# A change to a kernel

A Trainium2 kernel in Tile. Each change is traced through the code before it is run; then its result is given, and at the end why.

## The inputs

From the reference program:

~~~python
D_MODEL = 1024
BATCH = 1
SEQ = 1024
DEPTH = 1
DEC_BATCH = 8
DEC_SEQ = 8
PAST_LEN = 8192
PAGE_SIZE = 128
D_MIX = D_MODEL
D_A = D_MIX // 2
D_B = D_MIX - D_A
HEAD_A = 128
H_A = D_A // HEAD_A
DK = HEAD_A
DV = HEAD_A
HEAD_B = 128
H_B = D_B // HEAD_B
CHUNK_A = 64
CHUNK_B = 128
D_IN = 4 * D_A + 3 * D_B
EPS = 1e-6
kernel_name = "hymba_hgrn2_chunkmlp_step"
_first_inputs = setup_inputs
_narrow_inputs = setup_inputs
_drawn_inputs = setup_inputs
def setup_inputs(seed: int = 0) -> dict:
    key = jax.random.key(seed)
    ks = jax.random.split(key, 14)
    f32 = jnp.float32
    x_prompt = jax.random.normal(ks[0], (BATCH, SEQ, D_MODEL), f32)
    x_sample = jax.random.normal(ks[1], (DEC_BATCH, DEC_SEQ, D_MODEL), f32)
    state_hgrn = 0.3 * jax.random.normal(ks[2], (DEPTH, DEC_BATCH, H_A, DK, DV), f32)
    norm_g = 1.0 + 0.02 * jax.random.normal(ks[3], (DEPTH, D_MODEL), f32)
    w_in = jax.random.normal(ks[4], (DEPTH, D_MODEL, D_IN), f32) * D_MODEL ** -0.5
    lb_logits = 0.5 * jax.random.normal(ks[5], (DEPTH + 1, D_A), f32)
    hgrn_norm_g = 1.0 + 0.02 * jax.random.normal(ks[6], (DEPTH, D_A), f32)
    sgu_ln_g = 1.0 + 0.02 * jax.random.normal(ks[7], (DEPTH, D_B), f32)
    sgu_ln_b = 0.02 * jax.random.normal(ks[8], (DEPTH, D_B), f32)
    w_s = jax.random.normal(ks[9], (DEPTH, H_B, CHUNK_B, CHUNK_B), f32) * CHUNK_B ** -0.5
    b_s = 1.0 + 0.1 * jax.random.normal(ks[10], (DEPTH, H_B, CHUNK_B), f32)
    w_out = jax.random.normal(ks[11], (DEPTH, D_MIX, D_MODEL), f32) * D_MIX ** -0.5
    final_norm_g = 1.0 + 0.02 * jax.random.normal(ks[12], (D_MODEL,), f32)
    return {"x_prompt": x_prompt, "x_sample": x_sample, "state_hgrn": state_hgrn,
            "norm_g": norm_g, "w_in": w_in, "lb_logits": lb_logits,
            "hgrn_norm_g": hgrn_norm_g, "sgu_ln_g": sgu_ln_g, "sgu_ln_b": sgu_ln_b,
            "w_s": w_s, "b_s": b_s, "w_out": w_out, "final_norm_g": final_norm_g}
def setup_inputs(seed=0):
    import zlib
    import numpy as np
    out = dict(_first_inputs(seed))
    spreads = {}
    factors = {}
    for name, (base, spread) in spreads.items():
        noise = np.random.default_rng([zlib.crc32(name.encode()), seed]).standard_normal(out[name].shape)
        drawn = base * np.exp(spread * noise) if base else spread * noise
        out[name] = __import__('jax').numpy.asarray(drawn.astype(out[name].dtype))
    for name, factor in factors.items():
        out[name] = (out[name] * factor).astype(out[name].dtype)
    return out
def setup_inputs(seed=0):
    out = dict(_narrow_inputs(seed))
    wider = {'hgrn_norm_g': 8.4, 'sgu_ln_g': 3.18, 'sgu_ln_b': 3.33, 'final_norm_g': 3.25}
    for name, times in wider.items():
        mean = out[name].mean()
        out[name] = (mean + times * (out[name] - mean)).astype(out[name].dtype)
    return out
def setup_inputs(seed=0):
    import zlib
    import numpy as np
    out = dict(_drawn_inputs(seed))
    spreads = {}
    factors = {}
    for name, (base, spread) in spreads.items():
        noise = np.random.default_rng([zlib.crc32(name.encode()), seed]).standard_normal(out[name].shape)
        drawn = base * np.exp(spread * noise) if base else spread * noise
        out[name] = __import__('jax').numpy.asarray(drawn.astype(out[name].dtype))
    for name, factor in factors.items():
        out[name] = (out[name] * factor).astype(out[name].dtype)
    return out
~~~

## The kernel

This version passes the check below. Parts that the changes do not touch are left out, as marked.

~~~python
from collections import deque
from contextlib import ExitStack
import numpy as np
import concourse.bass as bass
import concourse.tile as tile
from concourse import mybir
from concourse._compat import with_exitstack
F32 = mybir.dt.float32
F32R = mybir.dt.float32r
AF = mybir.ActivationFunctionType
ALU = mybir.AluOpType
AX = mybir.AxisListType
PSUM = bass.MemoryType.PSUM
P = 128
D = 1024
KD = 8
SEQ = 1024
NB = 8
NS = 64
T = SEQ + NS
NH = 4
NT = 9
EPS = 1e-6
HALVES = (slice(0, 512), slice(512, 1024))
SPLIT = 4
GELU_C = 0.044715
GELU_S = 2.0 * 0.7978845608028654 * GELU_C
GROUPS = ((0, 384, 3), (384, 768, 3), (768, 1088, 2))
Q_COL, F_COL, I_COL, ZA_COL, U_COL, V_COL, ZB_COL = (512 * j for j in range(7))
def build_consts():
    parts, cols, at = [], {}, 0
    def put(name, a):
        nonlocal at
        full = np.zeros((P, a.shape[1]), np.float32)
        full[: a.shape[0]] = a
        parts.append(full)
        cols[name] = (at, at + a.shape[1])
        at += a.shape[1]
    s = np.arange(P)[:, None]
    sl = s % 32
    def versions(block, sub, t):
        n = block // sub
        out = []
        for b in range(32 // block):
            for gap in range(1, n):
                for j in range(gap, n):
                    for r in range(sub):
                        out.append((b * block + j * sub + r, b * n + j - gap))
        return out
    def level(block, sub):
        ls = versions(block, sub, None)
        return np.concatenate([(sl // sub == blk) for _, blk in ls], axis=1)
# ... lines 53 to 55 left out
    for gap in (1, 2, 3):
        for b in range(8):
            for r in range(gap, 4):
                m1.append(sl == 4 * b + r - gap)
    m1 = np.concatenate([diag] + m1, axis=1)
    half = np.concatenate([(sl < 16)] * 16, axis=1)
    put("mask", np.concatenate([m1, level(16, 4), half], axis=1))
    m4 = np.concatenate([(sl // 4 == 2 * b) for b in range(4) for _ in range(4)], axis=1)
    put("mask_s", np.concatenate([m1, m4], axis=1))
    put("blk", (s // 32 == np.arange(P)[None, :] // 32))
    put("triu", (np.arange(P)[None, :] >= s))
    put("seq", (s // 8 == np.arange(8)[None, :]))
    put("seq2", (s % 64 // 8 == np.arange(8)[None, :]))
    put("four", np.broadcast_to((np.arange(P)[None, :] // 32 == np.arange(P)[None, :] % 32 // 8), (P, P)))
    put("rep", (np.arange(64)[None, :] % 8 == s)[:8])
    return np.concatenate(parts, axis=1), cols
CONSTS, CCOL = build_consts()
@with_exitstack
def trunk(ctx, tc, x_prompt, x_sample, state, w_in, ln_g, ln_b, b_s, w_out, final_g, xt_prompt, xt_sample, gcols, cols12,
          wst_s, consts, y_prompt, y_sample, st_prompt, st_sample, vc_prompt, vc_sample):
    nc = tc.nc
    V, S, G, PE = nc.vector, nc.scalar, nc.gpsimd, nc.tensor
    GATE, BLK, LOW = V, G, V
    mmul = PE.matmul
    xp = x_prompt[0]
    xs = x_sample.rearrange("b t d -> (b t) d")
    yp = y_prompt[0]
    ys = y_sample.rearrange("b t d -> (b t) d")
    win = w_in[0]
    wout = w_out[0]
    tiles = [(i * P, P) for i in range(8)] + [(SEQ, NS)]
    ctx.enter_context(tc.manual_schedule(engines={mybir.EngineType.PE}))
    keep = ctx.enter_context(tc.tile_pool(name="keep", bufs=1))
    wst = ctx.enter_context(tc.tile_pool(name="wst", bufs=2))
    we = ctx.enter_context(tc.tile_pool(name="we", bufs=3, side="right"))
    hpool = tc.alloc_tile_pool(name="hpool", bufs=1, side="right")
    psm = ctx.enter_context(tc.tile_pool(name="psm", bufs=3, space=PSUM))
    pss = ctx.enter_context(tc.tile_pool(name="pss", bufs=1, space=PSUM))
    psx = ctx.enter_context(tc.tile_pool(name="psx", bufs=3, space=PSUM))
    def bank(pool, name):
        return pool.tile([P, 512], F32, tag=pool.name, name=name)
    def mult(o, a, b, eng=V):
        eng.tensor_tensor(o, a, b, op=ALU.mult)
    idt = keep.tile([P, P], F32, name="idt")
    cst = keep.tile([P, CONSTS.shape[1] - P], F32, name="cst")
    def const(name):
        a, b = CCOL[name]
        return cst[:, a - P:b - P]
    half_c = keep.tile([P, 8], F32, name="half_c")
    euler = keep.tile([P, 8], F32, name="euler")
    vm = keep.tile([P, 8, 9 * P], F32, name="vm")
    vis = keep.tile([P, 512], F32, name="vis")
    hT = hpool.tile([P, 2, KD, T], F32R, name="hT")
    col12 = keep.tile([P, 12], F32, name="col12")
    lb = keep.tile([P, NH], F32, name="lb")
    lb1 = keep.tile([P, NH], F32, name="lb1")
    qs = keep.tile([P, 8, 80], F32, name="qs")
    fs = keep.tile([P, NH, NS], F32, name="fs")
    ks = keep.tile([P, NH, NS], F32, name="ks")
    zs = keep.tile([P, NH, NS], F32, name="zs")
    wtm = tc.alloc_tile_pool(name="wtm", bufs=8, reuse_waits="tile")
    px = tc.alloc_tile_pool(name="px", bufs=1, reuse_waits="tile")
    hs = wtm.tile([P, KD, 2, NS], F32R, tag="hs", bufs=1, name="hs")
    ones = vm[:, 4, 7 * P:8 * P]
    RAW = (0, 1, 8)
    xcols, xrows, rms = {}, {}, {}
    def scratch(b):
        return vm[:, 4:8, 256 * b:256 * b + 256].rearrange("p h (j t) -> p h j t", j=2)
    def load_cols(i, k0=0, k1=KD, by=nc.sync, place=None):
        n = tiles[i][1]
        if place is not None:
            xcols[i] = at = scratch(place)
            src = (xt_prompt[i] if i < 8 else xt_sample).rearrange("p (h j) t -> p h j t", j=2)
            for h in range(4):
                by.dma_start(at[:, h, :, :n], src[:, h])
            return
        if i not in xcols:
            xcols[i] = px.tile([P, KD, P], F32, tag="xc", bufs=3, name=f"xc{i}")
        by.dma_start(xcols[i][:, k0:k1, :n], (xt_prompt[i] if i < 8 else xt_sample)[:, k0:k1])
    xcols[8] = vm[:, 4:8, 6 * P:7 * P].rearrange("p h (j t) -> p h j t", j=2)
    def load_sample(k0, k1):
        nc.sync.dma_start(vm[:, 4 + k0 // 2:4 + k1 // 2, 6 * P:7 * P],
                          xt_sample[:, k0:k1].rearrange("p (h j) t -> p h (j t)", j=2))
    def col(i, k):
        xc = xcols[i]
        return xc[:, k // 2, k % 2] if len(xc.shape) == 4 else xc[:, k]
    def load_rows(i, place=None):
        t0, n = tiles[i]
        src = xp[t0:t0 + n] if i < 8 else xs
        if place is None:
            xrows[i] = px.tile([P, D], F32, tag="xt", bufs=2, name=f"xt{i}")
        else:
            xrows[i] = vm[:, 0:4, 256 * place:256 * place + 256]
            src = src.rearrange("t (h c) -> t h c", h=4)
        nc.sync.dma_start(xrows[i][:n], src)
        if i == 8:
            nc.sync.dma_start(xrows[i][NS:], src)
    def rsqrt_mean(out, ss, n_cols, count, rows=P):
        G.tensor_scalar(out, ss, 1.0 / count, EPS, op0=ALU.mult, op1=ALU.add)
        G.tensor_tensor(out, out, half_c[:rows, :n_cols], op=ALU.pow)
    gcol = keep.tile([P, KD], F32, name="gcol")
    nc.scalar.dma_start(gcol, gcols)
    warm = px.tile([P, D], F32, tag="xs", bufs=2, name="warm")[:, :P]
    V.memset(warm, 0.0)
# ... lines 160 to 163 left out
    def warm_up(times):
        for _ in range(times):
            mmul(wps[:, :P], lhsT=warm, rhs=warm, start=True, stop=True)
    warm_up(10)
    def raw_parts(i, k):
        t0, n = tiles[i]
        return [hT[:, j, k, t0:t0 + n] if i < 8 else hs[:, k, j] for j in range(2)]
    def raw_high(i, k, eng=None):
        hi, n = raw_parts(i, k)[0], tiles[i][1]
        if eng:
            eng.tensor_scalar(hi, col(i, k)[:, :n], gcol[:, k:k + 1], None, op0=ALU.mult)
            return
        S.activation(hi, col(i, k)[:, :n], AF.Copy, scale=gcol[:, k:k + 1])
    def raw_low(i, k):
        hi, lo = raw_parts(i, k)
        V.scalar_tensor_tensor(lo, col(i, k)[:, :tiles[i][1]], gcol[:, k:k + 1], hi.bitcast(F32), op0=ALU.mult, op1=ALU.subtract)
    def rms_x(i):
        n = P
        ss = px.tile([P, 1], F32, name=f"ss{i}")
        x = xrows.pop(i)[:n]
        S.activation(x, x, AF.Square, accum_out=ss[:n])
        rsqrt_mean(ss[:n], ss[:n], 1, D, n)
        rms[i] = ss
        yield
    spread = {}
    def diag_x(i):
        n = tiles[i][1]
        dg = vm[:, 5 + len(spread) % 3, 7 * P:7 * P + n]
        G.tensor_scalar(dg[:n], idt[:n, :n], rms[i][:n], None, op0=ALU.mult)
        spread[i] = dg
    def spread_x(i):
        n = tiles[i][1]
        ps = bank(psx, f"rb{i}")[:, :n]
        mmul(ps, lhsT=ones[:n], rhs=spread[i][:n], start=True, stop=True)
        spread[i] = ps
    def norm_x(i):
        t0, n = tiles[i]
        ps = spread[i]
        xn = px.tile([P, KD, P], F32, tag="xs", bufs=2, name=f"xn{i}")[:, :, :n]
        hi, lo = (hT[:, j, :, t0:t0 + n] if i < 8 else hs[:, :, j] for j in range(2))
        for b in range(2):
            c = slice(4 * b, 4 * b + 4)
            for k in range(4 * b, 4 * b + 4):
                V.scalar_tensor_tensor(xn[:, k], col(i, k)[:, :n], gcol[:, k:k + 1], ps, op0=ALU.mult, op1=ALU.mult)
                yield
            S.activation(hi[:, c], xn[:, c], AF.Copy)
        for b in range(2):
            c = slice(4 * b, 4 * b + 4)
            V.tensor_tensor(lo[:, c], xn[:, c], hi[:, c].bitcast(F32), op=ALU.subtract)
            yield
        if i == 8:
            for j in range(2):
                nc.sync.dma_start(hT[:, j, :, t0:t0 + n].bitcast(F32), hs[:, :, j].bitcast(F32))
    wparts = {}
    def load_wtm(col, ks, place):
        st = place[0].tile([P, KD, P], F32, tag=place[1], name=f"wst{col}_{ks[0]}").rearrange("p k e -> p (k e)").rearrange(
            "p (j c) -> p j c", j=2)
        for k in ks:
            hi = wtm.tile([P, 512], F32R, tag="wth", name=f"wth{col}_{k}")
            lo = wtm.tile([P, 512], F32R, tag="wtl", name=f"wtl{col}_{k}")
            wparts[col, k] = (hi, lo, st[:, k % 2])
        return st
    def fetch_wtm(col, st, ks, by=nc.sync):
        src = win[ks[0] * P:(ks[-1] + 1) * P, col:col + 512].rearrange("(j p) c -> p j c", p=P)
        by.dma_start(st[:, ks[0] % 2:ks[0] % 2 + len(ks)], src)
    def high_wtm(col, k):
        hi, lo, st = wparts[col, k]
        S.activation(hi, st, AF.Copy)
    def low_wtm(col, k, eng):
        hi, lo, st = wparts[col, k]
        eng.tensor_tensor(lo, st, hi.bitcast(F32), op=ALU.subtract)
        wparts[col, k] = (hi, lo)
    def tm_part(ps, col, i, ks):
        t0, n = tiles[i]
        for k in ks:
            wh, wl = wparts[col, k]
            h, l = (hT[:, j, k, t0:t0 + n] if i < 8 else hs[:, k, j] for j in range(2))
            if i < 8:
                pairs = ((h, wh), (l, wh), (h, wl))
            else:
                pairs = ((hs[:, k].rearrange("p j t -> p (j t)"), wh), (h, wl))
            for p, (a, w) in enumerate(pairs):
                m = P if p == 0 else n
                mmul(ps[:m], lhsT=a, rhs=w, start=(k == 0 and p == 0), stop=(k == 7 and p == len(pairs) - 1),
                     skip_group_check=i == 8)
    def tm_group(col, i):
        ps = bank(psm, f"tm{col}_{i}")
        tm_part(ps, col, i, range(KD))
        return ps
    def folded(a, b, ps, scale=1.0):
        S.activation(a, ps, AF.Copy, scale=scale)
        nc.sync.dma_start(b[:NS], a[NS:])
        nc.sync.dma_start(b[NS:], a[:NS])
    fold = []
    def evac_i(i, ps):
        if i in RAW and i < 8:
            S.activation(vm[:, 0:4, i * P:i * P + P], ps.rearrange("p (h e) -> p h e", h=NH), AF.Copy, scale=rms[i])
        elif i < 8:
            S.activation(vm[:, 0:4, i * P:i * P + P], ps.rearrange("p (h e) -> p h e", h=NH), AF.Copy)
        else:
            t = px.tile([P, 2, 512], F32, tag="xs", bufs=2, name="ifold")
            folded(t[:, 0], t[:, 1], ps, rms[i])
            fold.append(lambda: V.tensor_tensor(vis, t[:, 0], t[:, 1], op=ALU.add))
    seq = [2, 3, 4, 5, 6, 7]
    places = [(we, "weh")] * 3 + [(we, "wel")] * 3
    s01 = load_wtm(I_COL, (0, 1), places[0])
    with tc.manual_schedule(engines={mybir.EngineType.Activation, mybir.EngineType.SP}):
        fetch_wtm(I_COL, s01, (0,))
        load_cols(0, 0, 2)
        load_cols(1, 0, 2, nc.scalar)
        fetch_wtm(I_COL, s01, (1,))
        load_sample(0, 4)
        load_cols(0, 2, 4)
        load_cols(1, 2, 4)
        fetch_wtm(I_COL, load_wtm(I_COL, (2, 3), places[1]), (2, 3))
        load_cols(0, 4, KD)
        load_cols(1, 4, KD)
        S.activation(lb, half_c[:, 0:NH], AF.Sigmoid)
        load_sample(4, KD)
        fetch_wtm(I_COL, load_wtm(I_COL, (4, 5), places[2]), (4, 5))
        nc.sync.dma_start(idt, consts[:, 0:P])
        fetch_wtm(I_COL, load_wtm(I_COL, (6, 7), places[3]), (6, 7))
        load_rows(2)
        load_cols(2)
        load_rows(0, place=2)
        load_rows(3)
        load_cols(3, place=1)
        load_rows(1, place=3)
        load_rows(8, place=1)
        nc.sync.dma_start(cst, consts[:, P:])
        nc.sync.dma_start(col12, cols12)
        load_rows(4)
        load_cols(4, place=2)
    ps0, ps1, ps8 = bank(psm, "tmi0"), bank(psm, "tmi1"), bank(psm, "tmi8")
    A = {mybir.EngineType.DVE, mybir.EngineType.Activation, mybir.EngineType.Pool}
    with tc.manual_schedule(engines=A):
        for k in range(KD):
            if k == 0:
                high_wtm(I_COL, k)
            raw_high(0, k)
            if k:
                high_wtm(I_COL, k)
            raw_high(8, k)
            raw_high(1, k, G)
            if k == 7:
                list(rms_x(2))
                diag_x(2)
                list(rms_x(0))
            raw_low(0, k)
            low_wtm(I_COL, k, V)
            raw_low(1, k)
            raw_low(8, k)
            tm_part(ps0, I_COL, 0, (k,))
            tm_part(ps1, I_COL, 1, (k,))
            if k == 7:
                spread_x(2)
            tm_part(ps8, I_COL, 8, (k,))
        list(norm_x(2))
        list(rms_x(3))
        diag_x(3)
        evac_i(0, ps0)
        list(rms_x(1))
        evac_i(1, ps1)
        list(rms_x(8))
        evac_i(8, ps8)
        makes = {2: (4,), 3: (5,), 4: (6,), 5: (7,)}
        diags = {2: (4, 0), 3: (5,), 4: (6, 1), 5: (7, 8)}
        spreads = {2: (3,), 3: (4, 0), 4: (5,), 5: (6, 1), 6: (7, 8)}
        evacs = {}
        cols = {2: (5, 0), 4: (6, 1), 5: (7, None)}
        redo = None
        for a, i in enumerate(seq):
            ps = bank(psx if i == 2 else psm, f"tmi{i}")
            tm_part(ps, I_COL, i, range(2))
            for j in spreads.get(i, ()):
                spread_x(j)
            tm_part(ps, I_COL, i, range(2, KD))
            if i in cols:
                load_cols(cols[i][0], place=cols[i][1])
            if {2: 5, 3: 6, 4: 7}.get(i):
                load_rows({2: 5, 3: 6, 4: 7}[i])
            new = spreads.get(i, ())
            for j in makes.get(i, ()):
                list(rms_x(j))
            for j in diags.get(i, ()):
                diag_x(j)
            if new:
                list(norm_x(new[0]))
            for j, p in evacs.pop(i, ()):
                evac_i(j, p)
            if redo is not None:
                list(redo)
                redo = None
            if new[1:]:
                redo = norm_x(new[1])
                for _ in range(4):
                    next(redo)
            if i == 3:
                fold.pop()()
            evacs[seq[a + 1] if a + 1 < len(seq) else None] = ((i, ps),)
        evac_i(*evacs[None][0])
    for b, place in enumerate((places[4], places[5], places[0], places[1])):
        fetch_wtm(V_COL, load_wtm(V_COL, (2 * b, 2 * b + 1), place), (2 * b, 2 * b + 1))
    for k in range(KD):
        high_wtm(V_COL, k)
        low_wtm(V_COL, k, G if k in (3, 6) else V)
    px.release()
    pv_ = tc.alloc_tile_pool(name="pv", bufs=1, reuse_waits="tile")
    bsB = pv_.tile([P, NH, P], F32, name="bsB")
    lnB = [pv_.tile([P, 512], F32, name=f"lnB{j}") for j in range(2)]
    WT = pv_.tile([P, NH, P], F32, name="WT")
    WTs = pv_.tile([NS, NH, NB, 8], F32, name="WTs")
    ws = pv_.tile([P, NH, P], F32, tag="va", bufs=2, name="ws")
    nc.scalar.dma_start(ws, wst_s)
    nc.scalar.dma_start(bsB, b_s[0].rearrange("h t -> (h t)").partition_broadcast(P).rearrange("p (h t) -> p h t", h=NH))
    nc.scalar.dma_start(lnB[0], ln_g[0].partition_broadcast(P))
    nc.scalar.dma_start(lnB[1], ln_b[0].partition_broadcast(P))
    def small_setup_1():
        l0, l1 = col12[:, 0:4], col12[:, 4:8]
        m = pv_.tile([P, NH], F32, name="lbm")
        e = pv_.tile([P, 2, NH], F32, name="lbe")
        V.tensor_tensor(m, l0, l1, op=ALU.max)
        V.tensor_tensor(e[:, 0], l0, m, op=ALU.subtract)
        V.tensor_tensor(e[:, 1], l1, m, op=ALU.subtract)
        ef = e.rearrange("p a b -> p (a b)")
        G.tensor_tensor(ef, euler, ef, op=ALU.pow)
        V.tensor_tensor(m, e[:, 0], e[:, 1], op=ALU.add)
        V.reciprocal(m, m)
        mult(lb, e[:, 0], m)
        V.tensor_scalar(lb1, lb, -1.0, 1.0, op0=ALU.mult, op1=ALU.add)
        mult(WT, ws, const("triu").unsqueeze(1).to_broadcast([P, NH, P]))
    def small_setup_2():
        ps = bank(psx, "psws")
        pv = ps[:NS, :32].rearrange("p (h t) -> p h t", h=NH)
        w8 = pv_.tile([8, NH, 8], F32, name="w8")
        V.tensor_copy(w8, WT[0:8, :, 0:8])
        mmul(ps[:NS, :32], lhsT=const("rep")[:8], rhs=w8.rearrange("p h t -> p (h t)"), start=True, stop=True)
        for h in range(NH):
            mult(WTs[:, h], pv[:, h].unsqueeze(1).to_broadcast([NS, NB, 8]),
                 const("seq")[:NS].unsqueeze(2).to_broadcast([NS, NB, 8]))
    vns = {}
    def evac_v(i, ps):
        n = tiles[i][1]
        if i == 8:
            fa, fb = (pv_.tile([P, 512], F32, name=f"vfold{j}") for j in range(2))
            folded(fa, fb, ps)
            src = fb[:n]
            V.tensor_tensor(src, fa[:n], fb[:n], op=ALU.add)
        else:
            src = ps[:n]
        a = pv_.tile([P, 512], F32, tag="va", bufs=2, name=f"va{i}")[:n]
        vn = pv_.tile([P, 512], F32, tag="vg", bufs=4, name=f"vg{i}")[:n]
        S.activation(a, src, AF.Square)
        V.scalar_tensor_tensor(a, a, 1.0 / GELU_C, src, op0=ALU.add, op1=ALU.mult)
        S.activation(a, a, AF.Sigmoid, scale=GELU_S)
        mult(vn, a, src)
        st = pv_.tile([P, 6], F32, tag="bst", bufs=2, name=f"bst{i}")[:n]
        mv = pv_.tile([P, 2], F32, tag="bmv", bufs=2, name=f"bmv{i}")[:n]
        rs = pv_.tile([P, 1], F32, tag="brs", bufs=2, name=f"brs{i}")[:n]
        V.bn_stats(st, vn)
        V.bn_aggr(mv, st)
        rsqrt_mean(rs, mv[:, 1:2], 1, 1.0, n)
        V.tensor_scalar(vn, vn, mv[:, 0:1], rs, op0=ALU.subtract, op1=ALU.mult)
        mult(vn, vn, lnB[0][:n])
        V.tensor_tensor(vn, vn, lnB[1][:n], op=ALU.add)
        if i == 7:
            nc.sync.dma_start(vc_prompt.rearrange("a b t h e -> (a b t) (h e)"), vn)
# ... lines 431 to 433 left out
    def mix(i):
        t0, n = tiles[i]
        vn = vns.pop(i)
        ps = bank(psx, f"mix{i}")
# ... lines 438 to 441 left out
        if i < 8:
            V.tensor_tensor(vm[:, 4:8, t0:t0 + n], pv, bsB, op=ALU.add)
        else:
            for h in range(NH):
                V.tensor_tensor(vm[:, 4 + h, t0:t0 + n].rearrange("p (b t) -> p b t", b=NB),
                                pv[:, h].rearrange("p (b t) -> p b t", b=NB),
                                bsB[:, h, 0:8].unsqueeze(1).to_broadcast([P, NB, 8]), op=ALU.add)
    order = []
    for h in range(NH):
# ... lines 451 to 453 left out
    col_of = {"f": F_COL, "q": Q_COL, "u": U_COL, "zb": ZB_COL, "za": ZA_COL}
    e_tiles = list(dict.fromkeys((kind, h) for kind, h, _ in order))
    wes = {}
    def load_we():
        if not e_tiles:
            return []
        kind, h = e_tiles.pop(0)
        col = col_of[kind] + P * h
        hi = we.tile([P, KD, P], F32R, tag="weh", name=f"weh{kind}{h}")
        lo = we.tile([P, KD, P], F32R, tag="wel", name=f"wel{kind}{h}")
        wes[kind, h] = (hi, lo)
        halves = []
        for b in range(2):
            st = wst.tile([P, 4, P], F32, tag="wst", name=f"wes{kind}{h}_{b}")
            nc.sync.dma_start(st, win[b * 512:(b + 1) * 512, col:col + P].rearrange("(k p) e -> p k e", p=P))
            halves.append((hi[:, 4 * b:4 * b + 4], lo[:, 4 * b:4 * b + 4], st))
        return halves
    def split_we(hi, lo, st, eng=G):
        S.activation(hi, st, AF.Copy)
        yield
        eng.tensor_tensor(lo, st, hi.bitcast(F32), op=ALU.subtract)
        yield
    def et_part(ps, kind, h, g, ks):
        a, b, _ = GROUPS[g]
        hi, lo = wes[kind, h]
        for k in ks:
            for p, (wt, j) in enumerate(((hi, 0), (hi, 1), (lo, 0))):
                mmul(ps[:, :b - a], lhsT=wt[:, k], rhs=hT[:, j, k, a:b], start=(k == 0 and p == 0), stop=(k == 7 and p == 2))
    def et_group(kind, h, g):
        ps = bank(psm, f"{kind}{h}_{g}")
        et_part(ps, kind, h, g, range(KD))
        return ps
    vseq = [2, 3, 8, 4, 5, 6, 7, 0, 1]
    mixes = {3: (2,), 4: (3,), 6: (4,), 7: (5,), 8: (8, 6), 9: (7,), 10: (0,), 11: (1,)}
    for a, i in enumerate(vseq):
        ps = tm_group(V_COL, i)
        if a in (0, 2):
            (small_setup_1, None, small_setup_2)[a]()
        for j in mixes.get(a, ()):
            mix(j)
        evac_v(i, ps)
        if a >= 7:
            for a in load_we():
                list(split_we(*a))
    for a in load_we():
        list(split_we(*a))
    first = []
    for a in range(3):
        first.append(et_group(*order[a]))
        mix(mixes[9 + a][0])
    pv_.release()
    wtm.release()
    pw = ctx.enter_context(tc.tile_pool(name="pw", bufs=1, reuse_waits="tile"))
    pe = ctx.enter_context(tc.tile_pool(name="pe", bufs=1, reuse_waits="tile"))
    ph = tc.alloc_tile_pool(name="ph", bufs=1, reuse_waits="tile")
    def sigmoid(ps, scale=1.0, src=None):
        n = ps.shape[1]
        sg = pe.tile([P, 384], F32, tag="sg", bufs=3, name="sg")[:, :n]
        S.activation(sg, ps if src is None else src, AF.Sigmoid, scale=scale)
        return sg
    units = {}
    born = deque()
    def evac_f(h, g, ps):
# ... lines 517 to 519 left out
        fk = ph.tile([P, 2, 384], F32, tag="fk", bufs=3, name=f"fk{h}_{g}")
        f, k = fk[:, 0, :n], fk[:, 1, :n]
        units[h, g] = (f, k)
        yield
        V.tensor_scalar(f, sg[:, :n], lb1[:, h:h + 1], lb[:, h:h + 1], op0=ALU.mult, op1=ALU.add)
        yield
        S.activation(k, f, AF.Copy, bias=1.0, scale=-1.0)
        if g == 2:
            V.tensor_scalar(fs[:, h], sg[:, n:], lb1[:, h:h + 1], lb[:, h:h + 1], op0=ALU.mult, op1=ALU.add)
            yield
            S.activation(ks[:, h], fs[:, h], AF.Copy, bias=1.0, scale=-1.0)
    def evac_q(h, g, ps):
# ... lines 532 to 534 left out
        qv = ph.tile([P, 12, 80], F32, tag="qv1", bufs=3, name=f"qv1_{h}_{g}")
        born.append(Unit(h, g, qv, *units.pop((h, g))))
        if (h, g) == (NH - 1, 2):
            born.append(Sample())
        yield
        by32 = lambda ap: ap.rearrange("p (b t) -> p b t", t=32)
        mult(qv[:, :n // 32, 0:32], by32(ps[:, :n]), by32(sg[:, :n]))
        yield
# ... lines 543 to 545 left out
    def evac_u(h, g, ps):
        a, b, _ = GROUPS[g]
        ps = ps[:, :b - a]
        x2 = pe.tile([P, 384], F32, tag="sg", bufs=3, name="x2")[:, :b - a]
        S.activation(x2, ps, AF.Square)
        yield
        V.scalar_tensor_tensor(x2, x2, 1.0 / GELU_C, ps, op0=ALU.add, op1=ALU.mult)
        yield
        sg = sigmoid(ps, GELU_S, x2)
# ... lines 555 to 558 left out
        yield
        m = vm[:, 4 + h, a:b]
        mult(m, m, sg, GATE)
        yield
    def evac_zb(h, g, ps):
        a, b, _ = GROUPS[g]
        ps = ps[:, :b - a]
        sg = sigmoid(ps)
        yield
        mult(sg, sg, ps)
        yield
        m = vm[:, 4 + h, a:b]
        mult(m, m, sg, GATE)
        yield
    gated, turned = {}, {}
    def evac_za(h, g, ps):
# ... lines 575 to 579 left out
        yield
        m = vm[:, h, a:a + n]
        if g == 2:
            mult(zs[:, h], sg[:, n:], ps[:, n:b - a])
# ... lines 584 to 586 left out
        if g == 2:
            gated[h] = True
            if h in turned:
                mult(vm[:, h, SEQ:T], vm[:, h, SEQ:T], zs[:, h])
                yield
    evac = {"f": evac_f, "q": evac_q, "u": evac_u, "zb": evac_zb, "za": evac_za}
    def level1(q1, f, k, k4, nblk):
        f4 = f.rearrange("p (b r) -> p b r", r=4)
        n4 = f4.shape[1]
        p2 = ph.tile([P, 192], F32, tag="p2", name="p2")[:, :2 * n4].rearrange("p (b r) -> p b r", r=2)
        a4 = ph.tile([P, 96], F32, tag="a4", name="a4")[:, :n4]
# ... lines 598 to 626 left out
    def level1_scores(d, pv, nc2):
        bc = lambda a, b, r: umask[:, a:b].rearrange("p (b r) -> p b r", r=r).unsqueeze(1).to_broadcast(
            [P, nc2, (b - a) // r, r])
        mult(d, pv[:, :, 0:32], mask[:, 0:32].unsqueeze(1).to_broadcast([P, nc2, 32]))
        yield
        d4 = d.rearrange("p c (b r) -> p c b r", r=4)
        for a, b, r in ((32, 56, 3), (56, 72, 2), (72, 80, 1)):
            V.copy_predicated(d4[:, :, :, 4 - r:4], bc(a, b, r), pv[:, :, a:b].rearrange("p c (b r) -> p c b r", r=r))
            yield
    states, plan = {}, {}
    class Unit:
        def __init__(self, h, g, qv, f, k):
            self.h, self.g, self.qv, self.f, self.k = h, g, qv, f, k
            self.t0, _, self.nch = GROUPS[g]
            self.n = 128 * self.nch
            self.c0 = self.t0 // P
            s = 3 * NH * h + 4 * g + 6
            self.window = (s - 4, s)
            self.todo, self.per = self.factors(), ((8, 4), (8, 4), (8, 4), (8, 4))
            for lag, stage in enumerate((self.scores, self.keys, self.updates, self.outputs, None, self.turn)):
                if stage:
                    plan.setdefault(s + lag, []).append(stage)
        def new(self, tag, cols, bufs=1):
            return ph.tile([P, cols], F32, tag=tag, bufs=bufs, name=f"{tag}_{self.h}_{self.g}")
        def factors(self):
# ... lines 652 to 656 left out
            q4 = new("qv4", 24 * 28).rearrange("p (b c) -> p b c", c=28)[:, :nb16]
            q4v = q4[:, :, 0:16].rearrange("p (b two) (m r) -> p b two m r", two=2, r=4)
            q4w = q4[:, :, 0:16].rearrange("p b (m r) -> p b m r", r=4)
            fw = self.f.rearrange("p (b m r) -> p b m r", m=4, r=4)
# ... lines 661 to 664 left out
            for r, src in enumerate(versions):
                for two in range(2):
                    mult(q4v[:, :, two, :, r], src[:, :, 4 * two:4 * two + 4, 0], fb[:, :, 4 * two:4 * two + 4, 0])
                    yield
            mult(a8, a4b[:, :, 0:4:2], a4b[:, :, 1:4:2])
# ... lines 670 to 719 left out
            a = a32.rearrange("p (c j) -> p c j", j=4)
            seg = lambda o: q32[:, :, o:o + 32]
            ab = lambda j: a[:, :, j:j + 1].to_broadcast([P, nch, 32])
            a64 = new("a64", 6)[:, :2 * nch].rearrange("p (c j) -> p c j", j=2)
            a96 = new("a96", 3)[:, :nch]
# ... lines 725 to 753 left out
        def scores(self):
            n, nch = self.n, self.nch
            q4, q16, q32 = self.q4, self.q16, self.q32
            ps = pss.tile([P, 1024], F32, tag="pss", name=f"sc{self.h}_{self.g}")
            pv = ps[:, :256 * nch].rearrange("p (c x) -> p c x", c=nch)
            for c in range(nch):
                o = lambda j, lo, hi: pv[32 * j:32 * j + 32, c, lo:hi]
                w = lambda k, j: k[:, 128 * c + 32 * j:128 * c + 32 * j + 32]
                for j in range(4):
                    mmul(o(j, 0, 80), lhsT=w(self.k, j), rhs=self.qv[:, 4 * c + j], start=True, stop=True)
# ... lines 764 to 775 left out
            d = ph.tile([P, 3, 32], F32, tag="d", bufs=2, name=f"d{self.h}_{self.g}")[:, :nch]
# ... lines 777 to 802 left out
        def updates(self):
            h, g, nch = self.h, self.g, self.nch
            ps = bank(psx, f"u{h}_{g}")
            for c in range(nch):
                mmul(ps[:, c * P:c * P + P], lhsT=self.kt[:, c * P:c * P + P], rhs=vm[:, h, (self.c0 + c) * P:(self.c0 + c + 1) * P],
                     start=True, stop=True)
            yield
            sn = ph.tile([P, 3, P], F32, tag="S", bufs=2, name=f"S{h}_{g}")
            prev = states.get(h)
            self.s_in = [prev]
            for c in range(nch):
# ... lines 814 to 816 left out
                else:
                    V.scalar_tensor_tensor(sn[:, c], prev, self.a128[:, c:c + 1], u, op0=ALU.mult, op1=ALU.add)
                prev = sn[:, c]
                self.s_in.append(prev)
                yield
            states[h] = prev
            if g == 2:
                nc.sync.dma_start(st_prompt[0, 0, h], prev)
        def outputs(self):
            h, g, n, nch = self.h, self.g, self.n, self.nch
            ps = bank(psx, f"o{h}_{g}")
            for c in range(nch):
                o = ps[:, c * P:c * P + P]
                s0 = self.s_in[c]
                mmul(o, lhsT=self.st[:, c].rearrange("p j t -> p (j t)"), rhs=vm[:, h, (self.c0 + c) * P:(self.c0 + c + 1) * P],
                     start=True, stop=s0 is None)
                if s0 is not None:
# ... lines 834 to 847 left out
        def turn(self):
            h, n = self.h, self.n
            ps = bank(psx, f"ot{h}_{self.g}")
            for c in range(self.nch):
                PE.transpose(ps[:, c * P:c * P + P], self.on[:, c * P:c * P + P], idt)
            yield
            S.activation(vm[:, h, self.t0:self.t0 + n], ps[:, :n], AF.Copy, scale=col12[:, 8 + h:9 + h])
            yield
    class Sample:
        def __init__(self):
            s = 3 * NH * (NH - 1) + 4 * 2 + 6 + 3
            self.window = (s - 3, s)
            self.todo, self.per = self.factors(), ((8, 4), (8, 4), (8, 4))
            plan.setdefault(s, []).append(self.scores)
            for j in range(6):
                plan.setdefault(s + 1 + j, []).append(lambda j=j: self.step(j))
        def new(self, tag, cols, bufs=1, dtype=F32):
            return ph.tile([P, cols], dtype, tag=tag, bufs=bufs, name=f"s_{tag}")
        def factors(self):
# ... lines 867 to 897 left out
            vh = new("k16", 512, dtype=F32R)
            S.activation(vh, vis, AF.Copy)
            V.tensor_tensor(vh[NS:], vis[NS:], vh[NS:].bitcast(F32), op=ALU.subtract)
            yield
            self.vh = vh
            yield from self.queries(0)
            yield from self.values(0)
        def scores(self):
            both = pss.tile([P, 1024], F32, tag="pss", name="s_sc")
            pv = both[:, :192].rearrange("p (c x) -> p c x", c=2)
            self.po = both[:, 512:]
            for p in range(2):
                w = lambda k, j: k[:, 128 * p + 32 * j:128 * p + 32 * j + 32]
                for j in range(4):
                    mmul(pv[32 * j:32 * j + 32, p, 0:80], lhsT=w(self.k, j), rhs=qs[:, 4 * p + j], start=True, stop=True)
# ... lines 913 to 924 left out
            d = ph.tile([P, 3, 32], F32, tag="d", bufs=2, name="s_d")[:, :2]
# ... lines 926 to 931 left out
            mult(self.st, d.unsqueeze(2).to_broadcast([P, 2, 4, 32]), blk.unsqueeze(1).to_broadcast([P, 2, 4, 32]), BLK)
            V.tensor_tensor(kl[:NS], ps[:NS], kh[:NS].bitcast(F32), op=ALU.subtract)
            yield
            self.kh, self.kl = kh, kl
        def load(self, p):
            for hh in range(2):
                for x in range(2):
                    tag, bufs, n = ("qv1", 3, 960) if hh == 0 else ("ring", 4, 512)
                    if (p, hh, x) == (1, 0, 1):
                        tag, bufs, n = "on", 1, 512
                    s0 = ph.tile([P, n], F32, tag=tag, bufs=bufs, name=f"s0_{p}{hh}{x}")[:, :512].rearrange(
                        "p (b v) -> p b v", b=4)
                    nc.sync.dma_start(s0, state[0, 4 * x:4 * x + 4, 2 * p + hh].rearrange("b k v -> k b v"))
                    self.s0[2 * p + hh, x] = s0
        def queries(self, p):
            qm = ph.tile([P, 672], F32, tag="qv32", name=f"qm_{p}")[:, :512].rearrange("p (j b t) -> p j b t", j=4, b=4)
            four = const("four").rearrange("p (b t) -> p b t", b=4)
            for j in range(4):
                mult(qm[:, j], self.q8[:, 128 * p + 32 * j:128 * p + 32 * j + 32].unsqueeze(1).to_broadcast([P, 4, 32]), four, BLK)
                yield
            self.qm[p] = qm
        def values(self, h):
            for x in range(2):
                vb = ph.tile([P, 4, P], F32R, tag="fk", bufs=3, name=f"vb_{h}_{x}")
                mult(vb, self.vh[:, h * P:h * P + P].bitcast(F32).unsqueeze(1).to_broadcast([P, 4, P]),
                     const("seq2")[:, 4 * x:4 * x + 4].unsqueeze(2).to_broadcast([P, 4, P]))
                self.vb[h, x] = vb
                yield
        def step(self, j):
            after = []
            if j in (0, 3):
                self.rows(j // 3)
            if j in (1, 2, 3, 4):
                after.append(self.state(j - 1))
                next(after[-1])
            if j == 5:
                after.append(self.turn())
                next(after[-1])
            yield
            if j == 4:
                after.append(self.outputs())
            for a in after:
                yield from a
            if j == 1:
# ... lines 976 to 979 left out
        def rows(self, p):
            po, qm = self.po[:, p * P:p * P + P], self.qm[p]
            for j in range(4):
                h = 2 * p + j // 2
                mmul(po[32 * j:32 * j + 32], lhsT=self.st[:, p, j], rhs=vis[:, h * P:h * P + P], start=True, stop=False)
            for b in range(4):
                for j in range(4):
                    mmul(po[32 * j:32 * j + 32], lhsT=qm[:, j, b], rhs=self.s0[2 * p + j // 2, j % 2][:, b], start=False,
                         stop=b == 3)
        def state(self, h):
            pus = []
            for x in range(2):
# ... lines 992 to 994 left out
                mmul(pu, lhsT=self.kl[:, h * P:h * P + P], rhs=vf, start=False, stop=True)
                pus.append(pu)
            yield
            for x, pu in enumerate(pus):
                four = slice(4 * x, 4 * x + 4)
                s0 = self.s0[h, x]
                for b in range(4):
                    V.scalar_tensor_tensor(s0[:, b], s0[:, b], self.a8[:, NB * h + 4 * x + b:NB * h + 4 * x + b + 1],
                                           pu[:, b * P:b * P + P], op0=ALU.mult, op1=ALU.add)
                    yield
                nc.sync.dma_start(st_sample[0, four, h].rearrange("b k v -> k b v"), s0)
        def outputs(self):
            on = self.new("k32", 256)
            ss = self.new("oss", 3, 2)[:, :2]
            for p in range(2):
                S.activation(on[:, p * P:p * P + P], self.po[:, p * P:p * P + P], AF.Square, accum_out=ss[:, p:p + 1])
            rsqrt_mean(ss, ss, 2, P)
            yield
            for p in range(2):
                S.activation(on[:, p * P:p * P + P], self.po[:, p * P:p * P + P], AF.Copy, scale=ss[:, p:p + 1])
            self.on = on
            yield
        def turn(self):
# ... lines 1018 to 1021 left out
            for h in range(NH):
                o, g = ps[:, h * NS:h * NS + NS], col12[:, 8 + h:9 + h]
                turned[h] = True
                if h in gated:
                    V.scalar_tensor_tensor(vm[:, h, SEQ:T], o, g, zs[:, h], op0=ALU.mult, op1=ALU.mult)
                else:
                    V.tensor_scalar(vm[:, h, SEQ:T], o, g, None, op0=ALU.mult)
                yield
    def round_robin(threads):
        threads = [t for t in threads if t is not None]
        while threads:
            for t in list(threads):
                try:
                    next(t)
                except StopIteration:
                    threads.remove(t)
    def share(unit, n):
        for _ in range(n):
            try:
                next(unit.todo)
            except StopIteration:
                unit.todo = None
                return
            yield
    def quota(m, part):
        while born and (m >= born[0].window[1] or born[0].todo is None):
            assert born[0].todo is None
            born.popleft()
        if not born or m < born[0].window[0]:
            return None
        unit = born[0]
        if part == 1 and m == unit.window[1] - 1:
            return share(unit, 999)
        return share(unit, unit.per[m - unit.window[0]][part])
    wo = {}
    def load_wo(k, pool=None, stage=None):
        if k == 4:
            hi, lo = (pw.tile([P, D], F32R, name=f"wo{j}{k}") for j in range(2))
        elif k < 4 or k == 7:
            hi, lo = (pool.tile([P, D], F32R, name=f"wo{j}{k}") for j in range(2))
        else:
            hi, lo = (we.tile([P, KD, P], F32R, tag=t, name=f"{t}_o{k}").rearrange("p k e -> p (k e)") for t in ("weh", "wel"))
        wo[k] = (hi, lo)
        halves = []
        for b in range(2):
            c = slice(512 * b, 512 * b + 512)
            st = stage() if stage else wst.tile([P, 512], F32, tag="wst", name=f"wos{k}_{b}")
            nc.sync.dma_start(st, wout[k * P:(k + 1) * P, c])
            halves.append((hi[:, c], lo[:, c], st))
        return halves
    firsts = []
    def split_first():
        firsts.extend(we.tile([P, KD, P], F32R, tag=t, name=f"mf{t}").rearrange("p k e -> p (k e)").rearrange(
            "p (k t) -> p k t", k=4) for t in ("weh", "wel"))
        hi, lo = firsts
        for t in range(2):
            c = slice(t * P, t * P + P)
            S.activation(hi[:, :, c], vm[:, 4:8, c], AF.Copy)
            yield
            V.tensor_tensor(lo[:, :, c], vm[:, 4:8, c], hi[:, :, c].bitcast(F32), op=ALU.subtract)
            yield
    splits = deque()
    groups = list(first)
    B = {mybir.EngineType.DVE, mybir.EngineType.Activation, mybir.EngineType.Pool}
    with tc.manual_schedule(engines=B):
        for m in range(len(order) + 1):
            stages = [stage() for stage in plan.get(m, ())]
            if 3 <= m < len(order):
                kind, h, g = order[m]
                ps = bank(psm, f"{kind}{h}_{g}")
                groups.append(ps)
                et_part(ps, kind, h, g, range(SPLIT))
            for stage in stages:
                next(stage)
            if 3 <= m < len(order):
                et_part(ps, kind, h, g, range(SPLIT, KD))
            if m < len(order) and order[m][2] == 2:
                splits.extend((m + 1, a) for a in load_we())
            if m in (48, 53, 59):
                splits.extend((m + 1, a) for a in load_wo(4 + (48, 53, 59).index(m)))
            ready = []
            if m:
                kind, h, g = order[m - 1]
                ready.append(evac[kind](h, g, groups[m - 1]))
                next(ready[0])
            round_robin(ready + [quota(m, 0)])
            late = []
            if splits and splits[0][0] <= m:
                late.append(split_we(*splits.popleft()[1], LOW))
            if m == 57:
                late.append(split_first())
            round_robin(stages + [quota(m, 1)] + late)
    while born:
        assert born.popleft().todo is None
    while splits:
        list(split_we(*splits.popleft()[1], LOW))
    assert max(plan) <= len(order)
    ph.release()
    pc1 = ctx.enter_context(tc.tile_pool(name="pc1", bufs=1, reuse_waits="tile"))
    split = {}
    def split_wo(k, pool, stage=None):
        for a in load_wo(k, pool, stage):
            list(split_we(*a, V))
    def split_01():
        t = pc1.tile([P, 2, 8, P], F32R, tag="mhl", bufs=2, name="mhl01").rearrange("p j k t -> p j (k t)").rearrange(
            "p j (k t) -> p j k t", k=4)
        S.activation(t[:, 0], vm[:, 0:4, 0:2 * P], AF.Copy)
        V.tensor_tensor(t[:, 1], vm[:, 0:4, 0:2 * P], t[:, 0].bitcast(F32), op=ALU.subtract)
        for i in range(2):
            c = slice(i * P, i * P + P)
            split[i] = lambda j, k, c=c: t[:, j, k, c] if k < 4 else firsts[j][:, k - 4, c]
    def split_m(i):
        t0, n = tiles[i]
        t = pc1.tile([P, 2, 8, P], F32R, tag="mhl", bufs=2, name=f"mhl{i}")
# ... lines 1136 to 1148 left out
    pc = tc.alloc_tile_pool(name="pc", bufs=1, side="right", reuse_waits="tile")
    cseq = [0, 1, 2, 3, 8, 4, 5, 6, 7]
    xrs = {}
    def load_r(i):
        t0, n = tiles[i]
        xr = pc.tile([P, D], F32, tag="xr", bufs=2, name=f"xr{i}")
        nc.sync.dma_start(xr[:n], xp[t0:t0 + n] if i < 8 else xs)
        xrs[i] = xr
    split_01()
    for k in range(4):
        split_wo(k, pc, lambda: pc1.tile([P, 512], F32, tag="wos", bufs=6, name="wos"))
    load_r(0)
    fgB = pc.tile([P, D], F32, name="fgB")
# ... lines 1162 to 1177 left out
    def finish(i, parts):
        t0, n = tiles[i]
        xr = xrs.pop(i)
        r = pc.tile([P, D], F32, tag="r", bufs=2, name=f"r{i}")
        junk = pc.tile([P, 512], F32, tag="junk", bufs=2, name=f"junk{i}")
        ss = pc.tile([P, 4], F32, tag="fss", bufs=2, name=f"fss{i}")
        for j, (ps, c) in enumerate(parts):
            w = c.stop - c.start
            V.tensor_tensor(r[:n, c], ps[:n, :w], xr[:n, c], op=ALU.add)
            if i == 8:
                fa = pc.tile([P, 512], F32, tag="junk", bufs=2, name=f"cfa{j}")
# ... lines 1189 to 1202 left out
        for lo, hi, act in ((0, 320, False), (640, 1024, True), (320, 640, False)):
# ... lines 1204 to 1215 left out
    for some in (korder[:2], korder[2:3], korder[3:4], korder[4:]):
# ... lines 1217 to 1231 left out
_INS = ["x_prompt", "x_sample", "state_hgrn", "w_in", "sgu_ln_g", "sgu_ln_b", "b_s", "w_out", "final_norm_g"]
def laid_out(a):
    return {
        "xt_prompt": a["x_prompt"][0].reshape(8, P, KD, P).transpose(0, 3, 2, 1),
        "xt_sample": a["x_sample"].reshape(NS, KD, P).transpose(2, 1, 0),
        "gcols": a["norm_g"][0].reshape(KD, P).T,
        "cols12": np.concatenate([a["lb_logits"].reshape(8, P), a["hgrn_norm_g"].reshape(NH, P)]).T,
        "wst_s": a["w_s"][0].transpose(2, 0, 1),
        "consts": CONSTS,
    }
_OUTS = [(1, SEQ, D), (NB, 8, D), (1, 1, NH, P, P), (1, NB, NH, P, P), (1, 1, P, NH, P), (1, NB, 8, NH, P)]
def kernel(**inputs):
# ... lines 1244 to 1249 left out
    for name, a in given.items():
        a = np.ascontiguousarray(a)
        arrays[f"in_{name}"] = a
        args.append(nc.dram_tensor(f"in_{name}", a.shape, mybir.dt.from_np(a.dtype), kind="ExternalInput").ap())
    for i, shape in enumerate(_OUTS):
        args.append(nc.dram_tensor(f"out_{i}", shape, F32, kind="ExternalOutput").ap())
# ... lines 1256 to 1260 left out
~~~

## The check

Each version is built for the chip and then run in the instruction-level simulator with its race detector on. The run must end, and the outputs must be finite and agree with the reference within bounds. A version can fail by a data race, a semaphore race, a deadlock, NaN or inf, wrong values, a read of memory that it has not written, or a refusal by the build. The simulator fills memory that was never written with NaN and refuses most reads of bytes that still belong to an earlier tile. Tile gives a tile its slot at its first write; tiles of one tag take their slots in the order in which the code first writes them, while other ready work may be reordered; a deadlock over slots is found when the kernel is built.

## Change 1, to the kernel above

~~~diff
--- before.py
+++ after.py
@@ -201,16 +201,19 @@
         ps = spread[i]
         xn = px.tile([P, KD, P], F32, tag="xs", bufs=2, name=f"xn{i}")[:, :, :n]
         hi, lo = (hT[:, j, :, t0:t0 + n] if i < 8 else hs[:, :, j] for j in range(2))
-        for b in range(2):
-            c = slice(4 * b, 4 * b + 4)
-            for k in range(4 * b, 4 * b + 4):
-                V.scalar_tensor_tensor(xn[:, k], col(i, k)[:, :n], gcol[:, k:k + 1], ps, op0=ALU.mult, op1=ALU.mult)
+        half = (slice(0, 4), slice(4, 8))
+        def low(c):
+            V.tensor_tensor(lo[:, c], xn[:, c], hi[:, c].bitcast(F32), op=ALU.subtract)
+        for k in range(KD):
+            V.scalar_tensor_tensor(xn[:, k], col(i, k)[:, :n], gcol[:, k:k + 1], ps, op0=ALU.mult, op1=ALU.mult)
+            if k % 4 == 3:
+                S.activation(hi[:, half[k // 4]], xn[:, half[k // 4]], AF.Copy)
+            yield
+            if k == 5:
+                low(half[0])
                 yield
-            S.activation(hi[:, c], xn[:, c], AF.Copy)
-        for b in range(2):
-            c = slice(4 * b, 4 * b + 4)
-            V.tensor_tensor(lo[:, c], xn[:, c], hi[:, c].bitcast(F32), op=ALU.subtract)
-            yield
+        low(half[1])
+        yield
         if i == 8:
             for j in range(2):
                 nc.sync.dma_start(hT[:, j, :, t0:t0 + n].bitcast(F32), hs[:, :, j].bitcast(F32))
@@ -285,8 +288,8 @@
         fetch_wtm(I_COL, load_wtm(I_COL, (6, 7), places[3]), (6, 7))
         load_rows(2)
         load_cols(2)
+        load_rows(3)
         load_rows(0, place=2)
-        load_rows(3)
         load_cols(3, place=1)
         load_rows(1, place=3)
         load_rows(8, place=1)
@@ -308,28 +311,24 @@
             if k == 7:
                 list(rms_x(2))
                 diag_x(2)
-                list(rms_x(0))
+                list(rms_x(3))
+                diag_x(3)
             raw_low(0, k)
             low_wtm(I_COL, k, V)
             raw_low(1, k)
             raw_low(8, k)
+            if k == 7:
+                spread_x(2)
             tm_part(ps0, I_COL, 0, (k,))
             tm_part(ps1, I_COL, 1, (k,))
-            if k == 7:
-                spread_x(2)
             tm_part(ps8, I_COL, 8, (k,))
         list(norm_x(2))
-        list(rms_x(3))
-        diag_x(3)
+        list(rms_x(0))
         evac_i(0, ps0)
-        list(rms_x(1))
-        evac_i(1, ps1)
-        list(rms_x(8))
-        evac_i(8, ps8)
         makes = {2: (4,), 3: (5,), 4: (6,), 5: (7,)}
         diags = {2: (4, 0), 3: (5,), 4: (6, 1), 5: (7, 8)}
         spreads = {2: (3,), 3: (4, 0), 4: (5,), 5: (6, 1), 6: (7, 8)}
-        evacs = {}
+        evacs = {2: ((1, ps1),), 3: ((8, ps8),)}
         cols = {2: (5, 0), 4: (6, 1), 5: (7, None)}
         redo = None
         for a, i in enumerate(seq):
@@ -350,17 +349,20 @@
             if new:
                 list(norm_x(new[0]))
             for j, p in evacs.pop(i, ()):
+                if j in RAW:
+                    list(rms_x(j))
                 evac_i(j, p)
             if redo is not None:
                 list(redo)
                 redo = None
             if new[1:]:
                 redo = norm_x(new[1])
-                for _ in range(4):
+                for _ in range(5):
                     next(redo)
-            if i == 3:
+            if i == 5:
                 fold.pop()()
-            evacs[seq[a + 1] if a + 1 < len(seq) else None] = ((i, ps),)
+            after = seq[a + 1] if a + 1 < len(seq) else None
+            evacs[after] = evacs.get(after, ()) + ((i, ps),)
         evac_i(*evacs[None][0])
     for b, place in enumerate((places[4], places[5], places[0], places[1])):
         fetch_wtm(V_COL, load_wtm(V_COL, (2 * b, 2 * b + 1), place), (2 * b, 2 * b + 1))
~~~

### Trace

1. The diff, in order.
 - `norm_x`: the first `lo` subtract moves between k=5 and k=6; tiles xn (tag "xs"), hi and lo are unchanged. A full run now has 10 yields (8 for k, 1 after `low(half[0])`, 1 at the end), as before (8+2).
 - SP list: `load_rows(3)` (tag "xt") moves ahead of `load_rows(0, place=2)`.
 - k=7: `rms_x(3)`, `diag_x(3)` replace `rms_x(0)`; `spread_x(2)` (psx bank) moves before the last ps0/ps1 matmuls.
 - Before the loop: `rms_x(0)` stays ahead of `evac_i(0)`; the evacuations of ps1 and ps8 leave and enter `evacs` at 2 and 3.
 - In the loop: `rms_x(j)` for j in RAW before `evac_i`; redo is advanced 5 times instead of 4; `fold.pop()()` moves from i == 3 to i == 5; `evacs` entries are concatenated.

2. `norm_x` body. k=3 issues the Copy of half 0 after xn[:,3] is written, and k=7 the Copy of half 1. `low(half[0])` follows the first Copy in program order and `low(half[1])` the second, so each `hi` is written before it is read. For i == 8 both DMAs come after both subtracts. Five `next` calls cover k=0..4, leaving k=5..7, both `low` calls and the Copy of half 1 for the rest. The values are unchanged.

3. Row loads. "xt" has 2 slots: xt2, xt3, then xt4. `load_rows(4)` waits on the Square of `rms_x(2)`, which needs only xt2, loaded earlier on SP. xt3 is also loaded before that wait, so `rms_x(3)` at k=7 is fed. xt5 at i=2 needs xt3 or xt4 released, and `rms_x(3)` is now earlier. No cycle among the rows.

4. Do the diagonals clobber each other? Plane = 5 + len(spread)%3. Order 2, 3, 4, 0, 5, 6, 1, 7, 8 gives planes 5, 6, 7, 5, 6, 7, 5, 6, 7. `spread_x(2)` reads plane 5 before `diag_x(0)` rewrites it at i=2; `spread_x(3)` at i=2 reads plane 6 before `diag_x(5)` at i=3. The order of calls is the same as before, so planes match.

5. Is rms present where it is used? rms[0] is made before the loop, used by `evac_i(0)` and `diag_x(0)` (i=2). rms[1] is made at i=2 and used at i=4. rms[8] is made at i=3 and used by `evac_i(8)` there and by `diag_x(8)` at i=5. All present.

6. Can `evac_i(2)` overwrite the sample rows? Rows 8 sit in vm[:,0:4,256:512], and `evac_i(2)` writes columns 256:384. At i=2 the concatenation forms evacs[3] = ((8, ps8), (2, ps)), so `rms_x(8)` reads first. Rows 0 (512:768) are consumed before evac 4 at i=5; rows 1 (768:1024) at i=2, before evac 6 at i=7. These bytes are read before reuse.

7. PSUM. psm holds ps0, ps1, ps8. tmi3 takes ps0's bank (evacuated before the loop), tmi4 takes ps1's (evac at i=2), tmi5 takes ps8's (evac at i=3). psx: rb2, tmi2, rb3; then rb4 and rb0 at i=3. rb4 can use rb2's bank; rb0 takes rb3's, or tmi2's after its evacuation, which does not need rb0. No PSUM cycle comes from these alone.

8. The tag "xs", bufs=2, holds warm, every xn and ifold. Who is alive when? Before the change: ifold is first written before the loop, `xn3`, `xn4`, `xn0` pass through the other slot, and `fold.pop()()` at the end of i=3 frees ifold, so xn5 has a slot at i=4 while xn0 is still half done. That timing fits two slots exactly.

9. After the change, by hand:
 - Before the loop: warm in slot 0, xn2 in slot 1; xn2 is finished by `list(norm_x(2))`.
 - i=2: `list(norm_x(3))` takes a free slot, say 0, and finishes.
 - i=3: `list(norm_x(4))` takes slot 1 and finishes. Then `evac_i(8, ps8)` runs `t = px.tile([P, 2, 512], F32, tag="xs", bufs=2, name="ifold")`, slot 0, written by the Copy and two DMAs. Its reader is the lambda in `fold`. Then `redo = norm_x(0)` is advanced 5 times: xn0 takes slot 1, with k=0..4 written.
 - End of i=3: the old pop is gone. ifold and xn0 are both live.

10. i=4: `spreads[4]` is (5,), so `new` is true and `list(norm_x(new[0]))` runs. Its first V write to xn5 needs an "xs" slot. Can slot 1 free? xn0's last uses are in `list(redo)`, which the code places after `norm_x(5)` and the evacs of i=4. Those uses are V instructions (k=5..7, both subtracts), and DVE is in `manual_schedule(engines=A)`, so they cannot be moved ahead of xn5's first write.

11. Can slot 0 free? ifold's last read is `V.tensor_tensor(vis, t[:, 0], t[:, 1], op=ALU.add)`, also on V, called at `if i == 5`, a whole iteration later. It is behind xn5 in the same fixed V order. Does the choice of slot numbers matter? No: two slots, two unfinished tiles, and a third tile whose first write precedes every release. `reuse_waits="tile"` names no extra slot; the `bufs=2` stands at every "xs" call.

12. Could a different engine release either? xn0's remaining ACT Copy of half 1 depends on V's k=5..7, and ifold needs the V add. Both releases therefore need V, which stands at xn5. The cycle is certain on every schedule that keeps V in order, and no left-out line sits between these calls.

13. Remaining place: xc7 at i=5 reuses an "xc" slot of a finished tile (xc2 after `norm_x(2)`); harmless.

14. Weighing: data placement, rms order, PSUM banks and values all hold. The late `fold.pop` together with the half-done redo leaves three tiles wanting two "xs" slots at i=4. The forecast is a slot deadlock, expected to be found while the kernel is built.

Verdict before the run: it deadlocks (chance of passing: 3 in 100).

### Result

The version deadlocked.

~~~text
DeadlockException: Deadlock detected!
Tile xn5_503 (needed by I-504, InstTensorScalarPtr from kernel.py::208) is waiting for a slot of tag 'xs' of pool 'px' (bufs=2); all of that tag's slots are held by ifold_452, xn0_457.
Tile wth2560_0_675 (needed by I-698, InstActivation from kernel.py::234) is waiting for a slot of tag 'wth' of pool 'wtm' (bufs=8); all of that tag's slots are held by wth1024_0_118, wth1024_1_120, wth1024_2_134, wth1024_3_136, wth1024_4_144, wth1024_5_146, wth1024_6_151, wth1024_7_153.
Tile wesu0_0_1177 (needed by I-1178, InstDMACopy from kernel.py::470) is waiting for a slot of tag 'wst' of pool 'wst' (bufs=2); all of that tag's slots are held by wesq0_0_1167, wesq0_1_1169.
Tile wehq0_1165 (needed by I-1171, InstActivation from kernel.py::474) is waiting for a slot of tag 'weh' of pool 'we' (bufs=3); all of that tag's slots are held by wehf0_1099, wst2560_4_686, wst2560_6_692.
If the tiles on a line above must be live at the same time, raise bufs= for their tag or give some of them another tag.
  line 1258, in kernel: with tile.TileContext(nc) as tc:
~~~

## Trying a fix

Steps 9 to 11 found it. The first line's holders `ifold_452` and `xn0_457` are the two "xs" tiles live after i=3; `xn5_503` wants a third slot. `if i == 5` is the fault: with `ifold` in "xs" at `bufs=2` and `xn0` left half done, the fold add must precede `norm_x(5)` in V's order, so it returns to `if i == 3`.

~~~diff
--- before.py
+++ after.py
@@ -360,5 +360,5 @@
                 for _ in range(5):
                     next(redo)
-            if i == 5:
+            if i == 3:
                 fold.pop()()
             after = seq[a + 1] if a + 1 < len(seq) else None
~~~

The add follows `evac_i(8, ps8)` and the five steps of `norm_x(0)`, so ifold is released before xn5's first write. At i=6 only xn1 is unfinished and xn7 takes xn6's slot, so two slots suffice. The add waits for ACT and two DMAs, none of which needs a later V instruction. The other lines of the message are blocked behind xn5. A fault in the left-out lines or another hidden one is a small risk. Chance of passing: 92 in 100.

The patched version passed the check.

The run confirms that returning the pop to i == 3 frees the slot for `xn5` and that the check raises nothing further; the patched version was not run on a chip. The patch cures the fault. It gives up the later add: V now waits there for `ifold`'s two DMAs. By the code, a pop at the head of i=4, before `norm_x(5)`, would also serve, but no run tried it.

## Why change 1 failed

Two rules of the check decide this: a tile takes its slot at its first write, and a deadlock over slots is found when the kernel is built. `manual_schedule(engines=A)` keeps V in program order, so a release placed behind the waiting write cannot come first. Before the change, the pop at i == 3 freed `ifold` in time.

On a chip. The build stops while the instructions are being ordered, so no program exists and nothing reaches a chip.

The trace in hindsight. The forecast was right, and steps 9 to 11 decided it. Step 8 already held the contrast, the old pop at i == 3. Step 9 is incomplete where it calls the lambda the reader of `ifold`: the two DMAs in `folded` read `t[:, 0]` too, and the lambda is only the last reader, which leaves the forecast unchanged. The build stop did not test steps 3 to 7 and 13, on rows, diagonals, statistics, sample rows, PSUM and 'xc'. The patched version leaves those lines as the change wrote them, and it passed.

To carry over. When a change moves a tile's first write or its last use on a manually ordered engine, go through every first write of that tag, also those that the change leaves in place. At each that stands in that order itself, list the earlier tiles whose release needs an instruction that stands later in that order; there must be fewer of them than `bufs`. Include readers deferred in a lambda and generators stopped part-way.
